# Input activation loads regrouped by token half and column half, with a semaphore for each load and the matching waits on TensorE and ScalarE

A Trainium2 kernel in raw Bass, reviewed for correctness before it was run.

## The reference

~~~python
import math
import jax, jax.numpy as jnp
from jax import lax
import numpy as np
D_MODEL = 1024
BATCH = 1
SEQ = 1024
DEPTH = 1
CHUNK = 64
HEAD_DIM = 64
SB_HEADS = D_MODEL // 4 // HEAD_DIM
SB_WIDTH = SB_HEADS * HEAD_DIM
SB_BLOCK = 128
LRU_WIDTH = D_MODEL // 2
LRU_BLOCKS = 8
LRU_BLOCK_DIM = LRU_WIDTH // LRU_BLOCKS
LRU_C = 8.0
CONV_WIDTH = 4
SWA_HEADS = D_MODEL // 4 // HEAD_DIM
SWA_KV_HEADS = 2
SWA_GROUP = SWA_HEADS // SWA_KV_HEADS
SWA_WIDTH = SWA_HEADS * HEAD_DIM
SWA_KV_WIDTH = SWA_KV_HEADS * HEAD_DIM
WINDOW = 128
WINDOW_CHUNKS = WINDOW // CHUNK
REL_BUCKETS = 32
REL_MAX_DIST = 128
D_MIX = SB_WIDTH + LRU_WIDTH + SWA_WIDTH
D_IN = 3 * SB_WIDTH + 2 * LRU_WIDTH + SWA_WIDTH + 2 * SWA_KV_WIDTH
D_FF = 4 * D_MODEL
EPS = 1e-6
NEG_INF = -1e30
kernel_name = "hymba_style_sb_rglru_swa_encoder"
def rms_norm(x, g):
    xf = x.astype(jnp.float32)
    y = xf * lax.rsqrt(jnp.mean(xf * xf, axis=-1, keepdims=True) + EPS)
    return (y * g.astype(jnp.float32)).astype(x.dtype)
def stick_breaking_attention(q, k, v):
    B, S, H, Dh = q.shape
    nb = S // SB_BLOCK
    scale = 1.0 / math.sqrt(Dh)
    qb = q.reshape(B, nb, SB_BLOCK, H, Dh).transpose(1, 0, 3, 2, 4)
    kf = k.transpose(0, 2, 1, 3)
    vf = v.transpose(0, 2, 1, 3)
    kpos = jnp.arange(S)
    def block(args):
        qi, bi = args
        z = jnp.einsum('bhqd,bhkd->bhqk', qi, kf).astype(jnp.float32) * scale
        qpos = bi * SB_BLOCK + jnp.arange(SB_BLOCK)
        before = kpos[None, :] < qpos[:, None]
        log_beta = jax.nn.log_sigmoid(z)
        log_1m = jnp.where(before, jax.nn.log_sigmoid(-z), 0.0)
        tail = lax.cumsum(log_1m, axis=3, reverse=True) - log_1m
        w = jnp.where(before, jnp.exp(log_beta + tail), 0.0)
        return jnp.einsum('bhqk,bhkd->bhqd', w.astype(vf.dtype), vf)
    out = lax.map(block, (qb, jnp.arange(nb)))
    return out.transpose(1, 0, 3, 2, 4).reshape(B, S, H * Dh)
def causal_depthwise_conv(x, w, b):
    C = x.shape[-1]
    y = lax.conv_general_dilated(
        x, w[:, None, :].astype(x.dtype), window_strides=(1,),
        padding=[(CONV_WIDTH - 1, 0)], dimension_numbers=('NWC', 'WIO', 'NWC'),
        feature_group_count=C)
    return y + b
def rg_lru(x, w_a, b_a, w_x, b_x, lam):
    B, S, C = x.shape
    xb = x.reshape(B, S, LRU_BLOCKS, LRU_BLOCK_DIM)
    r = jax.nn.sigmoid(jnp.einsum('bsnc,ncd->bsnd', xb, w_a).reshape(B, S, C) + b_a)
    i = jax.nn.sigmoid(jnp.einsum('bsnc,ncd->bsnd', xb, w_x).reshape(B, S, C) + b_x)
    log_a = -LRU_C * r.astype(jnp.float32) * jax.nn.softplus(-lam.astype(jnp.float32))
    a = jnp.exp(log_a)
    u = jnp.sqrt(-jnp.expm1(2.0 * log_a)) * (i * x).astype(jnp.float32)
    def combine(left, right):
        a1, b1 = left
        a2, b2 = right
        return a1 * a2, a2 * b1 + b2
    _, h = lax.associative_scan(combine, (a, u), axis=1)
    return h.astype(x.dtype)
def t5_bucket(rel):
    nb = REL_BUCKETS // 2
    max_exact = nb // 2
    ret = jnp.where(rel > 0, nb, 0)
    n = jnp.abs(rel)
    large = max_exact + (jnp.log(jnp.maximum(n, 1).astype(jnp.float32) / max_exact)
                         / math.log(REL_MAX_DIST / max_exact) * (nb - max_exact)).astype(jnp.int32)
    large = jnp.minimum(large, nb - 1)
    return ret + jnp.where(n < max_exact, n, large)
def relative_bias_band(rel_bias):
    qi = jnp.arange(CHUNK)[:, None]
    kj = jnp.arange(WINDOW)[None, :]
    rel = kj - (WINDOW_CHUNKS - 1) * CHUNK - qi
    return jnp.transpose(rel_bias[t5_bucket(rel)], (2, 0, 1)).astype(jnp.float32)
def sliding_window_sink_attention(q, k, v, sinks, bias_band):
    B, S, Hq, Dh = q.shape
    nC = S // CHUNK
    scale = 1.0 / math.sqrt(Dh)
    qc = q.reshape(B, nC, CHUNK, SWA_KV_HEADS, SWA_GROUP, Dh)
    def band(t):
        tc = t.reshape(B, nC, CHUNK, SWA_KV_HEADS, Dh)
        parts = [jnp.pad(tc, ((0, 0), (shift, 0), (0, 0), (0, 0), (0, 0)))[:, :nC]
                 for shift in reversed(range(WINDOW_CHUNKS))]
        return jnp.concatenate(parts, axis=2)
    kb, vb = band(k), band(v)
    cidx = jnp.arange(nC)[:, None]
    shift = WINDOW_CHUNKS - 1 - jnp.arange(WINDOW)[None, :] // CHUNK
    valid = cidx >= shift
    s = jnp.einsum('bcqhgd,bckhd->bhgcqk', qc, kb).astype(jnp.float32) * scale
    s = s + bias_band.reshape(SWA_KV_HEADS, SWA_GROUP, 1, CHUNK, WINDOW)
    s = jnp.where(valid[None, None, None, :, None, :], s, NEG_INF)
    sink = sinks.astype(jnp.float32).reshape(SWA_KV_HEADS, SWA_GROUP, 1, 1, 1)
    m = jnp.maximum(jnp.max(s, axis=-1, keepdims=True), sink)
    p = jnp.exp(s - m)
    w = p / (jnp.sum(p, axis=-1, keepdims=True) + jnp.exp(sink - m))
    o = jnp.einsum('bhgcqk,bckhd->bcqhgd', w.astype(vb.dtype), vb)
    return o.reshape(B, S, Hq * Dh)
def setup_inputs(seed: int = 0) -> dict:
    key = jax.random.key(seed)
    ks = jax.random.split(key, 20)
    f32 = jnp.float32
    L = DEPTH
    def nrm(k, shape, scale):
        return jax.random.normal(k, shape, f32) * scale
    def gain(k, shape):
        return 1.0 + 0.05 * jax.random.normal(k, shape, f32)
    a0 = jax.random.uniform(ks[10], (L, LRU_WIDTH), f32, 0.9, 0.999)
    return {
        "x": jax.random.normal(ks[0], (BATCH, SEQ, D_MODEL), f32),
        "g_pre_mix": gain(ks[1], (L, D_MODEL)),
        "w_in": nrm(ks[2], (L, D_MODEL, D_IN), D_MODEL ** -0.5),
        "conv_w": nrm(ks[3], (L, CONV_WIDTH, LRU_WIDTH), CONV_WIDTH ** -0.5),
        "conv_b": nrm(ks[4], (L, LRU_WIDTH), 0.01),
        "lru_wa": nrm(ks[5], (L, LRU_BLOCKS, LRU_BLOCK_DIM, LRU_BLOCK_DIM), LRU_BLOCK_DIM ** -0.5),
        "lru_ba": nrm(ks[6], (L, LRU_WIDTH), 0.01),
        "lru_wx": nrm(ks[7], (L, LRU_BLOCKS, LRU_BLOCK_DIM, LRU_BLOCK_DIM), LRU_BLOCK_DIM ** -0.5),
        "lru_bx": nrm(ks[8], (L, LRU_WIDTH), 0.01),
        "lru_lambda": jnp.log(a0) - jnp.log1p(-a0),
        "swa_sinks": nrm(ks[9], (L, SWA_HEADS), 0.5),
        "rel_bias": nrm(ks[11], (REL_BUCKETS, SWA_HEADS), 0.5),
        "g_group": gain(ks[12], (L, D_MIX)),
        "w_out": nrm(ks[13], (L, D_MIX, D_MODEL), D_MIX ** -0.5),
        "g_post_mix": gain(ks[14], (L, D_MODEL)),
        "g_pre_mlp": gain(ks[15], (L, D_MODEL)),
        "w_ff_in": nrm(ks[16], (L, D_MODEL, D_FF), D_MODEL ** -0.5),
        "w_ff_out": nrm(ks[17], (L, D_FF, D_MODEL), D_FF ** -0.5),
        "g_post_mlp": gain(ks[18], (L, D_MODEL)),
    }
def reference(x, g_pre_mix, w_in, conv_w, conv_b, lru_wa, lru_ba, lru_wx, lru_bx,
              lru_lambda, swa_sinks, rel_bias, g_group, w_out, g_post_mix,
              g_pre_mlp, w_ff_in, w_ff_out, g_post_mlp):
    B, S, _ = x.shape
    sizes = [SB_WIDTH, SB_WIDTH, SB_WIDTH, LRU_WIDTH, LRU_WIDTH,
             SWA_WIDTH, SWA_KV_WIDTH, SWA_KV_WIDTH]
    split_idx = [int(i) for i in np.cumsum(sizes)[:-1]]
    g_cuts = [SB_WIDTH, SB_WIDTH + LRU_WIDTH]
    bias_band = relative_bias_band(rel_bias)
    h = x
    for l in range(DEPTH):
        u = rms_norm(h, g_pre_mix[l])
        proj = jnp.einsum('bsd,de->bse', u, w_in[l])
        sq, sk, sv, rx, rg, cq, ck, cv = jnp.split(proj, split_idx, axis=-1)
        o_a = stick_breaking_attention(
            sq.reshape(B, S, SB_HEADS, HEAD_DIM),
            sk.reshape(B, S, SB_HEADS, HEAD_DIM),
            sv.reshape(B, S, SB_HEADS, HEAD_DIM))
        xc = causal_depthwise_conv(rx, conv_w[l], conv_b[l])
        o_b = rg_lru(xc, lru_wa[l], lru_ba[l], lru_wx[l], lru_bx[l], lru_lambda[l]) \
            * jax.nn.gelu(rg)
        o_c = sliding_window_sink_attention(
            cq.reshape(B, S, SWA_HEADS, HEAD_DIM),
            ck.reshape(B, S, SWA_KV_HEADS, HEAD_DIM),
            cv.reshape(B, S, SWA_KV_HEADS, HEAD_DIM),
            swa_sinks[l], bias_band)
        ga, gb, gc = jnp.split(g_group[l], g_cuts)
        mixed = jnp.concatenate(
            [rms_norm(o_a, ga), rms_norm(o_b, gb), rms_norm(o_c, gc)], axis=-1)
        y = jnp.einsum('bse,ed->bsd', mixed, w_out[l])
        h = h + rms_norm(y, g_post_mix[l])
        u = rms_norm(h, g_pre_mlp[l])
        f = jnp.square(jax.nn.relu(jnp.einsum('bsd,df->bsf', u, w_ff_in[l])))
        y = jnp.einsum('bsf,fd->bsd', f, w_ff_out[l])
        h = h + rms_norm(y, g_post_mlp[l])
    return h
_drawn_inputs = setup_inputs
def setup_inputs(seed=0):
    import zlib
    import numpy as np
    out = dict(_drawn_inputs(seed))
    spreads = {}
    factors = {'lru_ba': 41.591, 'lru_bx': 29.392, 'swa_sinks': 200.0}
    for name, (base, spread) in spreads.items():
        noise = np.random.default_rng([zlib.crc32(name.encode()), seed]).standard_normal(out[name].shape)
        drawn = base * np.exp(spread * noise) if base else spread * noise
        out[name] = __import__('jax').numpy.asarray(drawn.astype(out[name].dtype))
    for name, factor in factors.items():
        out[name] = (out[name] * factor).astype(out[name].dtype)
    return out
~~~

## The kernel before

This version passed the check below.

Parts that the change does not touch are left out, as marked.

~~~python
import math
from contextlib import ExitStack
import numpy as np
import concourse.bass as bass
from concourse import mybir
F32 = mybir.dt.float32
F32R = mybir.dt.float32r
U32 = mybir.dt.uint32
ALU = mybir.AluOpType
ACT = mybir.ActivationFunctionType
AX_X = mybir.AxisListType.X
P = 128
BANK = 512
S = 1024
D = 1024
HEAD = 64
CHUNK = 64
DFF = 4 * D
LRU_TILES = 4
EPS = 1e-6
NEG_INF = -1e30
SIGN = 0x80000000
LRU_C = 8.0
CONV_WIDTH = 4
SCALE = 1.0 / math.sqrt(HEAD)
GELU_C = 2.0 * math.sqrt(2.0 / math.pi)
TOK = S // P
KD = D // P
HALVES = S // BANK
GRANULE = 256
IN_COLS = [768, 1024, 1280, 1536, 0, 256, 512, 1792, 2048]
N_IN = len(IN_COLS)
OUT_K = 4
N_OUT = 4
FILL_BANKS = 13
FF_STEP = 512
N_STEPS = DFF // FF_STEP
G0 = N_IN + N_OUT
REL_BUCKETS = 32
REL_SPAN = 3 * CHUNK - 1
# ... lines 41 to 48 left out
def encoder_layer(nc, x, g_pre_mix, w_in, conv_w, conv_b, lru_wa, lru_ba, lru_wx, lru_bx,
                  lru_lambda, swa_sinks, rel_bias, g_group, w_out, g_post_mix, g_pre_mlp,
                  w_ff_in, w_ff_out, g_post_mlp, onehot, out):
    h_dram = nc.dram_tensor("h_spill", [S, D], F32, kind="Internal").ap()
    rel_dram = nc.dram_tensor("rel_row", [4, REL_SPAN + 1], F32, kind="Internal").ap()
    with ExitStack() as ctx:
        K = 1024
        base = (nc.sbuf_base + 31) // 32 * 32
        ACT_AT, W_AT, STAGE_AT, Y_AT, X_AT, WORK_AT, CONST_AT = (
# ... lines 58 to 66 left out
        def sem(name):
            return ctx.enter_context(nc.semaphore(name))
# ... lines 69 to 72 left out
        cvshift = at("cvshift", [P, TOK, P], ACT_AT + 12 * K)
        sb_e = at("sb_e", [P, 2, 2, BANK], ACT_AT + 16 * K)
        sb_l = at("sb_l", [P, 2, 2, BANK], ACT_AT + 24 * K)
        sb_w = at("sb_w", [P, 2, 2, BANK], ACT_AT + 32 * K)
        sb_carry = at("sb_carry", [P, 2, BANK], X_AT + 32 * K)
        neg_tri = at("neg_tri", [P, P], X_AT + 36 * K)
        neg_ones = at("neg_ones", [P, P], X_AT + 36 * K + 512)
# ... lines 80 to 92 left out
        y_gained = at("y_gained", [P, TOK, D], X_AT)
        relu = at("relu", [P, 2, S], X_AT + 32 * K)
        work = at("work", [P, 6, S], WORK_AT)
        f_sq = at("f_sq", [P, 2, S], WORK_AT)
        ident = const("ident", P)
        ones = const("ones", 1)
        rs_row = const("rs_row", S)
        bias_band = const("bias_band", 4 * P)
        g_pre_mix_c = const("g_pre_mix_c", KD)
        g_pre_mlp_c = const("g_pre_mlp_c", KD)
        g_group_c = const("g_group_c", KD)
        conv_w_c = const("conv_w_c", CONV_WIDTH * LRU_TILES)
        conv_b_c = const("conv_b_c", LRU_TILES)
        ba_c = const("ba_c", LRU_TILES)
        bx_c = const("bx_c", LRU_TILES)
        lam_c = const("lam_c", LRU_TILES)
        lam_t = const("lam_t", LRU_TILES)
        decay_c = const("decay_c", LRU_TILES)
        neg_decay_c = const("neg_decay_c", LRU_TILES)
        sink_c = const("sink_c", 4)
        rel_c = const("rel_c", 4)
        eps_c = const("eps_c", 1)
        sumsq = const("sumsq", TOK)
        var = const("var", 3 * TOK)
        ln_var = const("ln_var", 3 * TOK)
        rs0 = const("rs0", 3 * TOK)
        rs_t = const("rs_t", 3 * TOK)
        rstd = const("rstd", 3 * TOK)
        m_row = const("m_row", 2 * TOK)
        sink_e = const("sink_e", 2 * TOK)
        den = const("den", 2 * TOK)
        assert cursor[0] <= nc.sbuf_top
        gate_w = work[:, 5, :].rearrange("p (m c f) -> p m c f", m=2, c=LRU_TILES)
        onehot_c = work[0:REL_BUCKETS, 0, 0:REL_SPAN + 1]
        rel_row = work[0:4, 1, 0:REL_SPAN + 1]
        flip = work[0:CHUNK, 3, 0:P]
        rel_slide = work[0:CHUNK, 2, 0:4 * P].rearrange("p (h k) -> p h k", h=4)
        ps = ctx.enter_context(nc.psum_tensor("ps", [P, 8, BANK], F32))
        x_loaded = [sem(f"x_loaded{i}") for i in range(2)]
        gain_loaded, consts_loaded = sem("gain_loaded"), sem("consts_loaded")
        stage_loaded = [sem(f"stage_loaded{i}") for i in range(2)]
        w_hi_ready, w_lo_ready = sem("w_hi_ready"), sem("w_lo_ready")
        tables_ready, flip_ready = sem("tables_ready"), sem("flip_ready")
        gate_w_zero, gate_w_loaded = sem("gate_w_zero"), sem("gate_w_loaded")
        rel_summed, rel_copied, rel_stored, rel_back = (
            sem("rel_summed"), sem("rel_copied"), sem("rel_stored"), sem("rel_back"))
        band_ready, band_copied = sem("band_ready"), sem("band_copied")
        lam_abs, lam_ln, lam_done = sem("lam_abs"), sem("lam_ln"), sem("lam_done")
        sumsq_ready, rs0_ready, rstd_ready = (
            sem("sumsq_ready"), sem("rs0_ready"), sem("rstd_ready"))
        rs_spread, rs_row_ready, eps_ready = (
            sem("rs_spread"), sem("rs_row_ready"), sem("eps_ready"))
        xt_ready, u_hi_ready, u_lo_ready = (
            sem("xt_ready"), sem("u_hi_ready"), sem("u_lo_ready"))
        proj_ready, proj_copied = sem("proj_ready"), sem("proj_copied")
        conv_ready, gates_ready, gate_sig = (
            sem("conv_ready"), sem("gates_ready"), sem("gate_sig"))
        gelu_poly, gelu_sig, gelu_used = sem("gelu_poly"), sem("gelu_sig"), sem("gelu_used")
        decay_ready, one_minus, root_ready, lru_done = (
            sem("decay_ready"), sem("one_minus"), sem("root_ready"), sem("lru_done"))
        v_turned, v_copied, cv_shifted = sem("v_turned"), sem("v_copied"), sem("cv_shifted")
        win_scores, win_max, win_exp, win_probs = (
            sem("win_scores"), sem("win_max"), sem("win_exp"), sem("win_probs"))
        win_turned, win_pt, win_out, win_copied = (
            sem("win_turned"), sem("win_pt"), sem("win_out"), sem("win_copied"))
        z_ready, z_abs, sp_ln, log_raw, log_masked = (
            sem("z_ready"), sem("z_abs"), sem("sp_ln"), sem("log_raw"), sem("log_masked"))
        carry_ready, carry_copied, carry_added = (
            sem("carry_ready"), sem("carry_copied"), sem("carry_added"))
        expo_ready, w_raw, w_masked, pv_done, o_copied = (
            sem("expo_ready"), sem("w_raw"), sem("w_masked"),
            sem("pv_done"), sem("o_copied"))
        sq_summed = sem("sq_summed")
        grp_sq, grp_sum, grp_var, grp_rs0, mix_hi, mix_lo = (
            sem("grp_sq"), sem("grp_sum"), sem("grp_var"), sem("grp_rs0"),
            sem("mix_hi"), sem("mix_lo"))
        y_ready, y_added = sem("y_ready"), sem("y_added")
# ... lines 170 to 196 left out
        TILE_SETS = ((0, 1), (2, 3), (4, 5), (6,), (7,))
        N_SETS = len(TILE_SETS)
        GROUPS = ((2, 3, 4, 5), (6, 7), (0, 1))
# ... lines 200 to 216 left out
        SB = [(p, half, j, max(0, P * j - BANK * half))
# ... lines 218 to 225 left out
        def diagonal(s):
            return SB[s][2] * P >= SB[s][1] * BANK
        def masked(eng, s, raw, on_diagonal):
            if diagonal(s):
# ... lines 230 to 236 left out
        FILL = [([], []) for _ in SB]
        FILL_FROM = 4
        N_EARLY = 0
        k = 0
        for s in range(FILL_FROM, len(SB)):
            for slot in range(2):
                for _ in range(2 if slot == 0 or s % 3 else 1):
                    if slot and k == 0 or N_EARLY == FILL_BANKS:
                        break
                    FILL[s][slot].append((N_EARLY, k))
                    k = (k + 1) % OUT_K
                    if k == 0:
                        N_EARLY += 1
                        break
        assert k == 0
        def bank_out(n):
            return 5 if n < N_EARLY else 4 + n % 4
        def early(s):
            return sum(k == OUT_K - 1 for slots in FILL[:s] for slot in slots for _, k in slot)
        MIX_STEPS = (8, 10)
        SPLIT_STEP = next((s for s in range(len(SB)) if early(s) >= TOK), len(SB))
        @block.sync
        def _(sp):
            def half_granule(dst, src, piece, slot):
                if not (isinstance(piece, int) and piece < 2):
                    sp.wait_ge(w_lo_ready, piece - 1)
                sp.dma_start(dst, src).then_inc(stage_loaded[slot], 16)
            def load_in(g, w, col):
                for s in range(2):
                    half_granule(stage[:, s, :].rearrange("p (k n) -> p k n", k=4),
                                 w[BANK * s:BANK * (s + 1), bass.ds(col, GRANULE)]
                                 .rearrange("(k p) n -> p k n", p=P), 2 * g + s, s)
            def load_out(g, w, rows, col):
                for s in range(2):
                    half_granule(stage[:, s, :].rearrange("p (k n) -> p k n", k=2),
                                 w[bass.ds(rows[s], 2 * P), col:col + BANK]
                                 .rearrange("(k p) n -> p k n", p=P), 2 * g + s, s)
            for half in range(2):
                for i in range(4 * half, 4 * half + 4):
                    sp.dma_start(y[:, i, :], x[0, P * i:P * (i + 1), :])\
                        .then_inc(x_loaded[half], 16)
                load_in(half, w_in[0], IN_COLS[half])
            sp.dma_start(onehot_c, onehot).then_inc(consts_loaded, 16)
            sp.dma_start(rel_c[0:REL_BUCKETS, :], rel_bias).then_inc(consts_loaded, 16)
            with nc.allow_non_contiguous_dma(reason="small vectors of one element a partition"):
                for dst, src in ((g_pre_mlp_c, g_pre_mlp), (g_group_c, g_group)):
                    sp.dma_start(dst[:, :], src[0].rearrange("(k p) -> p k", p=P))\
                        .then_inc(consts_loaded, 16)
                for dst, src in ((conv_b_c, conv_b), (ba_c, lru_ba), (bx_c, lru_bx),
                                 (lam_c, lru_lambda)):
                    sp.dma_start(dst[:, :], src[0].rearrange("(c p) -> p c", p=P))\
                        .then_inc(consts_loaded, 16)
                sp.dma_start(conv_w_c[:, :].rearrange("p (w c) -> p w c", w=CONV_WIDTH),
                              conv_w[0].rearrange("w (c p) -> p w c", p=P))\
                    .then_inc(consts_loaded, 16)
            sp.dma_start(sink_c[:, :], swa_sinks.partition_broadcast(P))\
                .then_inc(consts_loaded, 16)
            sp.wait_ge(gate_w_zero, 1)
            for m, w in enumerate((lru_wa, lru_wx)):
                for blk in range(2 * LRU_TILES):
                    r = HEAD * (blk % 2)
                    sp.dma_start(gate_w[r:r + HEAD, m, blk // 2, r:r + HEAD], w[0, blk])\
                        .then_inc(gate_w_loaded, 16)
            for g in range(2, N_IN):
                load_in(g, w_in[0], IN_COLS[g])
                if g == 2:
                    sp.wait_ge(rel_copied, 1)
                    sp.dma_start(rel_dram, rel_row).then_inc(rel_stored, 16)
                    sp.wait_ge(rel_stored, 16)
                    sliding = bass.AP(rel_dram.tensor, 0, [[1, CHUNK], [REL_SPAN + 1, 4], [1, P]])
                    sp.dma_start(rel_slide, sliding).then_inc(rel_back, 16)
            for n in range(2):
                load_out(N_IN + n, w_out[0], (2 * P, 4 * P), 512 * n)
            load_out(N_IN + 2, w_out[0], (0, 6 * P), 0)
            load_out(N_IN + 3, w_out[0], (0, 6 * P), 512)
            sp.wait_ge(expo_ready, len(SB))
            for i in range(4):
                sp.dma_start(x_again[:, i, :], x[0, P * i:P * (i + 1), :])\
                    .then_inc(xb_loaded[0], 16)
# ... lines 316 to 347 left out
        N_CONST_LOADS = 10
# ... lines 349 to 393 left out
                return nc.gpsimd.affine_select(out=t, in_=t, compare_op=ALU.is_gt, fill=0.0,
                                               base=0, pattern=[[0, 2], [1, P]],
                                               channel_multiplier=-1)
            def weights_mask(s):
                if diagonal(s):
                    b, c0 = s % 2, SB[s][3]
                    pool.wait_ge(w_raw, s + 1)
                    keep_before(sb_w[:, b, :, c0:c0 + P]).then_inc(w_masked, 1)
            for s, (p, half, j, c0) in enumerate(SB):
                if diagonal(s):
                    pool.wait_ge(log_raw, s + 1)
                    keep_before(sb_l[:, s % 2, :, c0:c0 + P]).then_inc(log_masked, 1)
                if s:
                    weights_mask(s - 1)
                if s == 1:
                    sum_squares(1, [work[:, 4, :], work[:, 5, :]])
            weights_mask(len(SB) - 1)
            sum_squares(2, [work[:, 4, :], work[:, 5, :]])
            pool.wait_ge(rows_loaded, 16)
            for i in range(TOK - 1):
                pool.wait_ge(y_added, banks_out(3) + 2 * (i + 1))
                nc.gpsimd.tensor_tensor(y_gained[:, i, :], y[:, i, :], work[:, 4, :], ALU.mult)\
                    .then_inc(y_gain_done, 1)
            pool.wait_ge(rows_loaded, 32)
            pool.wait_ge(hid_ready, 8 * N_STEPS)
            for i in range(TOK - 1):
                pool.wait_ge(y_added, Y0 + 16 * (N_STEPS - 1) + 8 + i + 1)
                nc.gpsimd.tensor_tensor(out_gained[:, i, :], y[:, i, :], work[:, 4, :], ALU.mult)\
                    .then_inc(out_gain_done, 1)
        @block.tensor
        def _(pe):
            def three_passes(dst, stat, mov, first, last):
                nc.tensor.matmul(dst, stat[0], mov[0], start=first, stop=False)
                nc.tensor.matmul(dst, stat[0], mov[1], start=False, stop=False)
                return nc.tensor.matmul(dst, stat[1], mov[0], start=False, stop=last)
            def turn_inputs(first, half, ks=range(KD)):
                for k in ks:
                    t = KD * half + k
                    if k == 0 and first == 0:
                        pe.wait_ge(x_loaded[half], 64)
                    elif k == 0:
                        pe.wait_ge(h_ready, 4 * (half + 1))
                    if t >= 4:
                        pe.wait_ge(u_lo_ready, first + t - 3)
                    elif first:
                        pe.wait_ge(y_added, Y0 - 3 + t)
                    for i in range(4):
                        mm = nc.tensor.transpose(ps[:, 4 + t % 4, P * i:P * (i + 1)],
                                                 y[:, 4 * half + i, P * k:P * (k + 1)], ident[:, :])
                    mm.then_inc(xt_ready, 1)
            def feature_major(slot, n, half, last_inc, first=None, g=None):
                whi, wlo = w_slot(w_hi, slot, "in"), w_slot(w_lo, slot, "in")
                for k in range(KD):
                    if first is not None:
                        pe.wait_ge(u_lo_ready, first + KD * half + k + 1)
                        if k % 4 == 0:
                            pe.wait_ge(w_lo_ready, 2 * g + k // 4 + 1)
                    cols = slice(P * n, P * (n + 1))
                    toks = slice(BANK * half, BANK * (half + 1))
                    mm = three_passes(ps[:, 2 * n + half, :],
                                      (whi[:, k, cols], wlo[:, k, cols]),
                                      (act_hi[:, k, toks], act_lo[:, k, toks]),
                                      k == 0, k == KD - 1)
                mm.then_inc(last_inc, 1)
            def first_granule(first, g, inc):
                turn_inputs(first, 0)
                feature_major(g % 2, 0, 0, inc, first, g)
                turn_inputs(first, 1, range(4))
                feature_major(g % 2, 1, 0, inc)
                turn_inputs(first, 1, range(4, KD))
                feature_major(g % 2, 0, 1, inc, first, g)
                pe.wait_ge(rstd_ready, 1 if first == 0 else 2 + N_SETS)
                if first == 0:
                    pe.wait_ge(tables_ready, 1)
                for i in range(TOK):
                    mm = nc.tensor.matmul(ps[:, 6 + i // 4, P * (i % 4):P * (i % 4 + 1)],
                                          rstd[:, i:i + 1].to_broadcast([P, P]), ident[:, :],
                                          start=True, stop=True)
                mm.then_inc(rs_spread, 1)
                feature_major(g % 2, 1, 1, inc)
            def token_major(slot, a_hi, a_lo, s, ks, bank, first=0, last=OUT_K - 1):
                whi, wlo = w_slot(w_hi, slot, "out"), w_slot(w_lo, slot, "out")
                for k in ks:
                    toks = slice(P * s, P * (s + 1))
                    mm = three_passes(ps[:, bank, :],
                                      (a_hi[:, k, toks], a_lo[:, k, toks]),
                                      (whi[:, k, :], wlo[:, k, :]), k == first, k == last)
                return mm
            pe.wait_ge(flip_ready, 1)
            def gates(c):
# ... lines 484 to 489 left out
                for m in range(2):
                    for half in range(HALVES):
                        mm = nc.tensor.matmul(ps[:, 4 + 2 * m + half, :], gate_w[:, m, c, :],
                                              work[:, 0, BANK * half:BANK * (half + 1)],
                                              start=True, stop=True)
                mm.then_inc(gates_ready, 1)
# ... lines 496 to 532 left out
            def window_scores(h):
                kv, qt = h // 2, cq_t[h % 2]
                rows = slice(HEAD * kv, HEAD * (kv + 1))
                b = 2 * (h % 2)
                if h == 0:
# ... lines 538 to 577 left out
            def scores(s):
# ... lines 579 to 583 left out
                for a in range(2):
                    rows = slice(HEAD * a, HEAD * (a + 1))
                    mm = nc.tensor.matmul(ps[:, 2 * (s % 2) + a, c0:],
                                          sk_t[p][rows, P * j:P * (j + 1)],
                                          sq_t[p][rows, BANK * half + c0:BANK * (half + 1)],
                                          start=True, stop=False, skip_group_check=True)
                mm.then_inc(z_ready, 1)
# ... lines 591 to 638 left out
            def recurrent_out(n, ks=range(OUT_K)):
                g, s = divmod(n, TOK)
                if s == 0 and ks[0] == 0:
                    pe.wait_ge(w_lo_ready, 2 * (N_IN + g + 1))
                if ks[0]:
# ... lines 644 to 678 left out
            for g in range(2, N_OUT):
                slot = (N_IN + g) % 2
                pe.wait_ge(w_lo_ready, 2 * (N_IN + g + 1))
                for s in range(TOK):
# ... lines 683 to 685 left out
                    for i, k in enumerate((2, 0)):
                        pe.wait_ge(mix_lo, 6 + 2 * i)
                        pe.wait_ge(y_added, n + i - 3)
                        token_major(slot, act_hi, act_lo, s, (k, k + 1), bank_out(n + i),
                                    first=k, last=k + 1).then_inc(y_ready, 1)
                    if g == 2 and s == 0:
                        group_sums(2, 0, work[:, 4, :])
            def mlp_step(q, first):
                for a in range(2):
                    g = G0 + 4 * q + a
                    if first and a == 0:
                        first_granule(2 * KD, G0, hid_ready)
                        continue
# ... lines 699 to 727 left out
        def _(act):
# ... lines 729 to 740 left out
            def squares(i, junk):
# ... lines 742 to 744 left out
                nc.scalar.activation(junk, y[:, i, :], ACT.Square,
                                     accum_out=sumsq[:, i:i + 1]).then_inc(sumsq_ready, 1)
            def first_rsqrt(cols, used):
                act.wait_ge(sumsq_ready, n_squares[0])
                if used:
                    act.wait_ge(rs0_ready, used)
                    act.wait_ge(rstd_ready, used)
                after(nc.scalar.activation(ln_var[:, cols], sumsq[:, cols], ACT.Ln,
                                           scale=1.0 / D, bias=eps_c[:, :]))
                nc.scalar.activation(rs0[:, cols], ln_var[:, cols], ACT.Exp, scale=-0.5)\
                    .then_inc(rs0_ready, 1)
            def spread_copy():
                act.wait_ge(rs_spread, spread_copy.n)
                nc.scalar.copy(rs_row[:, :], ps[:, 6:8, :].rearrange("p b n -> p (b n)"))\
                    .then_inc(rs_row_ready, 1)
                spread_copy.n += 1
            spread_copy.n = 1
            def group_rsqrt(grp):
                cols = slice(TOK * grp, TOK * (grp + 1))
                act.wait_ge(grp_var, grp + 1)
                after(nc.scalar.activation(ln_var[:, cols], var[:, cols], ACT.Ln))
                nc.scalar.activation(rs0[:, cols], ln_var[:, cols], ACT.Exp, scale=-0.5)\
                    .then_inc(grp_rs0, 1)
            def round_inputs(first, half, gain, ks=range(KD)):
                for k in ks:
                    t = first + KD * half + k
                    act.wait_ge(xt_ready, t + 1)
                    nc.scalar.activation(act_hi[:, k, BANK * half:BANK * (half + 1)],
                                         ps[:, 4 + t % 4, :], ACT.Copy, scale=gain[:, k:k + 1])\
                        .then_inc(u_hi_ready, 1)
            with nc.allow_non_contiguous_dma(reason="one element a partition"):
                act.dma_start(g_pre_mix_c[:, :], g_pre_mix[0].rearrange("(k p) -> p k", p=P))\
                    .then_inc(gain_loaded, 16)
            nc.scalar.preload_act_table_set("natural_log_exp_and_others")
            act.wait_ge(gain_loaded, 16)
            round_inputs(0, 0, g_pre_mix_c)
            split_hi(0, 0)
            act.wait_ge(eps_ready, 1)
            for i in range(4):
                squares(i, work[:, 4, :])
            act.wait_ge(x_loaded[1], 64)
            for i in range(4, TOK):
                squares(i, work[:, 4, :])
            first_rsqrt(slice(0, TOK), 0)
            act.wait_ge(lam_abs, 1)
            after(nc.scalar.activation(lam_t[:, :], lam_t[:, :], ACT.Exp))
            nc.scalar.activation(lam_t[:, :], lam_t[:, :], ACT.Ln, bias=1.0).then_inc(lam_ln, 1)
            round_inputs(0, 1, g_pre_mix_c)
            spread_copy()
            split_hi(1, 1)
            def recurrent(c):
                a, b, cc, dd, poly = (work[:, 0, :], xr[:, c, :], work[:, 1, :], work[:, 2, :],
                                      work[:, 4, :])
                act.wait_ge(gates_ready, c + 1)
                nc.scalar.activation(b, ps[:, 4:6, :], ACT.Sigmoid,
                                     bias=ba_c[:, c:c + 1]).then_inc(gate_sig, 1)
                if c:
                    act.wait_ge(lru_done, c)
                else:
                    act.wait_ge(band_copied, 1)
                    act.wait_ge(lam_done, 1)
                nc.scalar.activation(cc, ps[:, 6:8, :], ACT.Sigmoid,
                                     bias=bx_c[:, c:c + 1]).then_inc(gate_sig, 1)
                act.wait_ge(gelu_poly, c + 1)
                nc.scalar.activation(poly, poly, ACT.Sigmoid, scale=GELU_C).then_inc(gelu_sig, 1)
                act.wait_ge(gate_sig, 2 * c + 2)
                nc.scalar.activation(dd, b, ACT.Tanh, scale=decay_c[:, c:c + 1])\
                    .then_inc(decay_ready, 1)
                act.wait_ge(decay_ready, 2 * c + 1)
                nc.scalar.activation(b, b, ACT.Exp, scale=neg_decay_c[:, c:c + 1])\
                    .then_inc(decay_ready, 1)
                act.wait_ge(one_minus, c + 1)
                nc.scalar.activation(dd, dd, ACT.Sqrt).then_inc(root_ready, 1)
            for g in range(N_IN):
                if g == 1:
                    act.wait_ge(rel_summed, 1)
                    nc.scalar.copy(rel_row, ps[0:4, 4, 0:REL_SPAN + 1]).then_inc(rel_copied, 1)
                if g == 2:
                    act.wait_ge(band_ready, 1)
# ... lines 824 to 879 left out
            def output_copy(s):
                p, half = SB[s][:2]
                act.wait_ge(pv_done, s + 1)
                nc.scalar.copy(o_t[p][:, BANK * half:BANK * (half + 1)], ps[:, 4, :])\
                    .then_inc(o_copied, 1)
            for s in range(len(SB)):
# ... lines 886 to 892 left out
                if not first_of_chain(s):
# ... lines 894 to 897 left out
                    nc.scalar.copy(sb_carry[:, :, c1:], ps[:, 6:8, c1:]).then_inc(carry_copied, 1)
                if s >= 2 and last_of_chain(s - 2):
                    output_copy(s - 2)
                if s == 1:
# ... lines 902 to 923 left out
            for j, tiles in enumerate(TILE_SETS):
                act.wait_ge(y_added, banks_out(3) + 2 * (tiles[-1] + 1))
                for i in tiles:
                    squares(i, work[:, 5, :])
                first_rsqrt(slice(tiles[0], tiles[-1] + 1), 1)
            act.wait_ge(y_ready, Y0)
            for half, ks, tiles in ((0, range(4), (0, 1)), (0, range(4, KD), (2, 3)),
                                    (1, range(4), (4, 5, 6, 7)), (1, range(4, KD), ())):
                round_inputs(2 * KD, half, g_pre_mlp_c, ks)
                for i in tiles:
                    act.wait_ge(h_ready, i + 1)
                    squares(i, work[:, 5, :])
                if tiles and tiles[-1] == TOK - 1:
                    first_rsqrt(slice(0, TOK), 1 + N_SETS)
            spread_copy()
            def hidden(q, n):
# ... lines 940 to 959 left out
            for j, tiles in enumerate(TILE_SETS):
                act.wait_ge(y_added, Y0 + 16 * (N_STEPS - 1) + 8 + tiles[-1] + 1)
                for i in tiles:
                    squares(i, work[:, 5, :])
                first_rsqrt(slice(tiles[0], tiles[-1] + 1), 2 + N_SETS)
        @block.vector
        def _(dve):
# ... lines 967 to 971 left out
            def split_lo(g, slot):
                for s in range(2):
                    dve.wait_ge(w_hi_ready, 2 * g + s + 1)
                    cols = slice(1024 * s, 1024 * (s + 1))
                    nc.vector.tensor_tensor(w_lo[:, slot, cols], stage[:, s, :],
                                            w_hi[:, slot, cols].bitcast(F32), ALU.subtract)\
                        .then_inc(w_lo_ready, 1)
            def newton(cols):
                v, r0, t, r = var[:, cols], rs0[:, cols], rs_t[:, cols], rstd[:, cols]
                after(nc.vector.tensor_tensor(t, r0, r0, ALU.mult))
                after(nc.vector.tensor_tensor(t, t, v, ALU.mult))
                after(nc.vector.tensor_scalar(t, t, -0.5, 1.5, ALU.mult, ALU.add))
                return nc.vector.tensor_tensor(r, r0, t, ALU.mult)
            def rsqrt(cols, ready):
                dve.wait_ge(rs0_ready, ready)
                after(nc.vector.tensor_scalar(var[:, cols], sumsq[:, cols], 1.0 / D, EPS,
                                              ALU.mult, ALU.add))
                newton(cols).then_inc(rstd_ready, 1)
                dve.wait_ge(rstd_ready, ready)
            def group_variance(grp, bank):
                cols = slice(TOK * grp, TOK * (grp + 1))
                dve.wait_ge(grp_sum, grp + 1)
                nc.vector.tensor_scalar(var[:, cols], ps[:, bank, 0:TOK],
                                        1.0 / (P * len(GROUPS[grp])), EPS, ALU.mult, ALU.add)\
                    .then_inc(grp_var, 1)
            def group_rsqrt(grp):
                dve.wait_ge(grp_rs0, grp + 1)
                after(newton(slice(TOK * grp, TOK * (grp + 1))))
            def rest_inputs(first, half, gain, ks=range(KD)):
                for k in ks:
                    t = first + KD * half + k
                    dve.wait_ge(u_hi_ready, t + 1)
                    toks = slice(BANK * half, BANK * (half + 1))
                    nc.vector.scalar_tensor_tensor(
                        out=act_lo[:, k, toks], in0=ps[:, 4 + t % 4, :], scalar=gain[:, k:k + 1],
# ... lines 1007 to 1014 left out
            after(nc.vector.tensor_scalar(decay_c[:, :], lam_c[:, :], -1.0, 0.0, ALU.mult, ALU.max))
            rsqrt(slice(0, TOK), 1)
            dve.wait_ge(lam_ln, 1)
            after(nc.vector.tensor_tensor(decay_c[:, :], decay_c[:, :], lam_t[:, :], ALU.add))
# ... lines 1019 to 1061 left out
            def copy_scaled(g, half, n):
                dve.wait_ge(proj_ready, 4 * g + 2 * half + n + 1)
                toks = slice(BANK * half, BANK * (half + 1))
                src = ps[:, 2 * n + half, :]
                scale = SCALE if g in (4, 7) else 1.0
                if g < 7 or g == 8:
                    parts = [(proj_tile(g, n)[:, toks], slice(0, P))]
                else:
                    rows = slice(HEAD * n, HEAD * (n + 1))
                    parts = [(cq_t[0][rows, toks], slice(0, HEAD)),
                             (cq_t[1][rows, toks], slice(HEAD, P))]
                for dst, rows in parts:
                    ins = nc.vector.scalar_tensor_tensor(out=dst, in0=src[rows, :], scalar=scale,
# ... lines 1075 to 1153 left out
            def recurrent_row(n):
                g, s = divmod(n, TOK)
                dve.wait_ge(y_ready, n + 1)
                dst = (y_early if s < 4 else y)[:, s, BANK * g:BANK * (g + 1)]
                nc.vector.tensor_scalar(dst, ps[:, bank_out(n), :], rstd[:, s:s + 1], None,
                                        ALU.mult).then_inc(y_added, 1)
# ... lines 1160 to 1202 left out
            def gain_last(gained, row):
                after(nc.vector.tensor_tensor(gained[:, TOK - 1, :], y[:, TOK - 1, :], row,
                                              ALU.mult))
            def norm_set(j, first, gained, gain_done, residual, inc):
                tiles = TILE_SETS[j]
                rsqrt(slice(tiles[0], tiles[-1] + 1), first + j)
                for i in tiles:
                    if i < TOK - 1:
# ... lines 1211 to 1222 left out
            for g in range(2, N_OUT):
                cols = slice(BANK * (g % 2), BANK * (g % 2 + 1))
                for s in range(TOK):
                    for grp in (1, 2):
                        n = banks_out(g) + 2 * s + grp - 1
                        dve.wait_ge(y_ready, n + 1)
                        if grp == 2 or s >= 4:
                            dve.wait_ge(y_added, n)
                        if g == 2 and s == 0 and grp == 2:
                            group_variance(2, 0)
                            group_rsqrt(2)
                        nc.vector.scalar_tensor_tensor(
                            out=y[:, s, cols], in0=ps[:, bank_out(n), :],
                            scalar=rstd[:, TOK * grp + s:TOK * grp + s + 1],
                            in1=(y_early if grp == 1 and s < 4 else y)[:, s, cols],
                            op0=ALU.mult, op1=ALU.add).then_inc(y_added, 1)
                    if g == 3 and s % 2 and s > 1:
                        norm_mix(s // 2 - 1)
                    if g == 3 and s == 0:
                        split_lo(G0, G0 % 2)
                if g == 2:
# ... lines 1244 to 1251 left out
            rest_inputs(2 * KD, 1, g_pre_mlp_c, range(4))
            rsqrt(slice(0, TOK), 2 + N_SETS)
            rest_inputs(2 * KD, 1, g_pre_mlp_c, range(4, KD))
            dve.wait_ge(rs_row_ready, 2)
            dve.wait_ge(h_stored, 16 * TOK)
            def hidden(q, n, start):
                b = n % 2
                dve.wait_ge(hid_ready, 8 * q + 4 * (n // 2) + 3 + n % 2)
                if not (start and n < 2):
                    dve.wait_ge(hid_hi, 4 * q + n - 1)
                    dve.wait_ge(hid_lo, 4 * q + n - 1)
# ... lines 1263 to 1273 left out
            def add_y(q, c, s, start):
                cols = slice(BANK * c, BANK * (c + 1))
                dve.wait_ge(y_ready, Y0 + 16 * q + 8 * c + s + 1)
                if start:
                    nc.vector.tensor_copy(y[:, s, cols], ps[:, 4 + s % 4, :])\
                        .then_inc(y_added, 1)
                else:
                    nc.vector.tensor_tensor(y[:, s, cols], ps[:, 4 + s % 4, :], y[:, s, cols],
                                            ALU.add).then_inc(y_added, 1)
            def mlp_step(q, start=False, last=False):
# ... lines 1284 to 1295 left out
                for s in range(TOK):
                    add_y(q, 1, s, start)
                    if last and s == 3:
                        dve.wait_ge(h_loaded, 16)
                    if last and s % 2 and s > 1:
                        norm_out(s // 2 - 1)
            mlp_step(0, start=True)
# ... lines 1303 to 1310 left out
INPUTS = ["x", "g_pre_mix", "w_in", "conv_w", "conv_b", "lru_wa", "lru_ba", "lru_wx", "lru_bx",
          "lru_lambda", "swa_sinks", "rel_bias", "g_group", "w_out", "g_post_mix", "g_pre_mlp",
          "w_ff_in", "w_ff_out", "g_post_mlp"]
def kernel(**inputs):
# ... lines 1315 to 1318 left out
    for name in [*INPUTS, "onehot"]:
        a = bucket_onehot() if name == "onehot" else np.ascontiguousarray(inputs[name])
        arrays[f"in_{name}"] = a
        args.append(nc.dram_tensor(f"in_{name}", a.shape, mybir.dt.from_np(a.dtype),
                                   kind="ExternalInput").ap())
    out = nc.dram_tensor("out", (1, S, D), F32, kind="ExternalOutput").ap()
# ... lines 1325 to 1328 left out
~~~

## The change

The eight row-tile loads of `x` become four larger loads. Each covers four token tiles and one 512-column half, and each has its own semaphore. The transposes of feature tiles 0 to 3 can then start once the first column half has landed, while the second is still in flight. ScalarE's sums of squares read whole rows, so they wait for both column halves of their token half.

~~~diff
--- before.py
+++ after.py
@@ -127,9 +127,9 @@
         rel_row = work[0:4, 1, 0:REL_SPAN + 1]
         flip = work[0:CHUNK, 3, 0:P]
         rel_slide = work[0:CHUNK, 2, 0:4 * P].rearrange("p (h k) -> p h k", h=4)
         ps = ctx.enter_context(nc.psum_tensor("ps", [P, 8, BANK], F32))
-        x_loaded = [sem(f"x_loaded{i}") for i in range(2)]
+        x_loaded = [sem(f"x_loaded{i}") for i in range(4)]
         gain_loaded, consts_loaded = sem("gain_loaded"), sem("consts_loaded")
         stage_loaded = [sem(f"stage_loaded{i}") for i in range(2)]
         w_hi_ready, w_lo_ready = sem("w_hi_ready"), sem("w_lo_ready")
         tables_ready, flip_ready = sem("tables_ready"), sem("flip_ready")
@@ -271,11 +271,13 @@
                     half_granule(stage[:, s, :].rearrange("p (k n) -> p k n", k=2),
                                  w[bass.ds(rows[s], 2 * P), col:col + BANK]
                                  .rearrange("(k p) n -> p k n", p=P), 2 * g + s, s)
             for half in range(2):
-                for i in range(4 * half, 4 * half + 4):
-                    sp.dma_start(y[:, i, :], x[0, P * i:P * (i + 1), :])\
-                        .then_inc(x_loaded[half], 16)
+                for c in range(2):
+                    cols = slice(BANK * c, BANK * (c + 1))
+                    sp.dma_start(y[:, 4 * half:4 * half + 4, cols],
+                                 x[0, BANK * half:BANK * (half + 1), cols]
+                                 .rearrange("(i p) d -> p i d", p=P)).then_inc(x_loaded[2 * half + c], 16)
                 load_in(half, w_in[0], IN_COLS[half])
             sp.dma_start(onehot_c, onehot).then_inc(consts_loaded, 16)
             sp.dma_start(rel_c[0:REL_BUCKETS, :], rel_bias).then_inc(consts_loaded, 16)
             with nc.allow_non_contiguous_dma(reason="small vectors of one element a partition"):
@@ -428,10 +430,10 @@
                 return nc.tensor.matmul(dst, stat[1], mov[0], start=False, stop=last)
             def turn_inputs(first, half, ks=range(KD)):
                 for k in ks:
                     t = KD * half + k
-                    if k == 0 and first == 0:
-                        pe.wait_ge(x_loaded[half], 64)
+                    if k % 4 == 0 and first == 0:
+                        pe.wait_ge(x_loaded[2 * half + k // 4], 16)
                     elif k == 0:
                         pe.wait_ge(h_ready, 4 * (half + 1))
                     if t >= 4:
                         pe.wait_ge(u_lo_ready, first + t - 3)
@@ -779,11 +781,14 @@
             act.wait_ge(gain_loaded, 16)
             round_inputs(0, 0, g_pre_mix_c)
             split_hi(0, 0)
             act.wait_ge(eps_ready, 1)
+            for c in range(2):
+                act.wait_ge(x_loaded[c], 16)
             for i in range(4):
                 squares(i, work[:, 4, :])
-            act.wait_ge(x_loaded[1], 64)
+            for c in range(2):
+                act.wait_ge(x_loaded[2 + c], 16)
             for i in range(4, TOK):
                 squares(i, work[:, 4, :])
             first_rsqrt(slice(0, TOK), 0)
             act.wait_ge(lam_abs, 1)
~~~

## The check

The check is the build for the chip, then a run in the instruction-level simulator with its race detector on. The run must end, and the outputs must be finite and agree with the reference within bounds. The ways it can end:

A. it passes
B. a data race: two accesses to the same memory (SBUF, PSUM or DRAM) that nothing orders, a PSUM bank conflict among them
C. a semaphore race: a wait that different increments can meet, or an increment or clear that is not ordered with a wait and can change what the wait sees
D. deadlock or hang: instructions wait on each other for ever, whether the build finds the cycle, the simulator stops, or the run times out
E. NaN or inf turns up in an output or on the way
F. wrong values: finite, but they differ from the reference by more than the check allows
G. a read of memory that was never written or still holds another tile's data, or an access out of bounds
H. the build refuses the kernel: no space, an operand or instruction that the hardware rules do not allow, or a check of the builder such as low-precision accumulation
I. the chip stops the program with an error

## The review, before the run

**Placement of the data.** The destination `y[:, 4 * half:4 * half + 4, cols]` has shape [128, 4, 512]. The source is 512 rows by 512 columns, rearranged as `"(i p) d -> p i d"` with p=128. Row 512·half + 128·i + p therefore lands in partition p, tile 4·half + i, which is the old layout. Over half and c in {0, 1}, the four loads cover all 8 tiles and 1024 columns exactly once. The last dimension is a contiguous 2 KiB run and dim 0 walks partitions, the same form that `load_in` already uses. Shapes and dtypes match.

**Increments against waits.** `x_loaded` now has indices 0 to 3. Index 2·half + c receives exactly one increment of 16, and every visible wait on it is for 16. No two loads share a semaphore, so a partial count from one load cannot meet another's wait. No visible line still waits for 64. A leftover wait in the omitted lines would hang, but the visible uses form a complete set.

**TensorE reads of `y`.** Transpose k reads columns 128·k to 128·k+127. Tiles k=0..3 stay in columns 0..511 and k=4..7 in 512..1023. The wait fires at `k % 4 == 0 and first == 0` on `x_loaded[2 * half + k // 4]`:
- Half 0 runs all of `range(KD)` and waits on index 0 at k=0, then on index 1 at k=4.
- Half 1 is split into `range(4)` and `range(4, KD)`. The first call waits on index 2, and the second begins at k=4 and waits on index 3.

For the MLP call, `first` is 16. The first condition is false and `elif k == 0` still takes the `h_ready` wait. At k=4 no load wait is needed there.

**ScalarE reads of `y`.** `squares(i, ...)` reads a full row. Indices 0 and 1 are waited on before tiles 0 to 3, and indices 2 and 3 before tiles 4 to 7. The first pair is redundant, since `round_inputs(0, 0, ...)` already followed eight transposes, but it is harmless.

**Deadlock.** SP issues both half-0 loads, the granule-0 weights and both half-1 loads with no wait between them. The first SP wait is piece 2, for `w_lo_ready` ≥ 1. That needs ScalarE's `split_hi(0, 0)`, which needs only half 0 to be transposed and rounded. Half 1's loads are already issued, so no cycle appears.

**Reuse of `y`.** Later writers of `y` follow the projections. `rs_spread` comes after the last half-1 transpose, and `rstd` comes after all the squares. TensorE has by then waited on all four loads, so no later write can overtake a load.

**PSUM, numerics and resources.** The banks `4 + t % 4` and their `u_lo_ready` waits are unchanged. The arithmetic and its order are unchanged. Two extra semaphores are small against the 256 on the core, of which some are reserved. The new Python names `c` and `cols` are local to their block functions and shadow nothing visible.

**Least trusted place.** While TensorE reads columns 0..511 of tiles 0 to 3, the second load is writing columns 512..1023 of the same tiles. The bytes are disjoint but interleaved by tile. A detector that compared only the lowest and highest address would report a race. One that follows the access pattern sees none, and the hardware has no conflict. The two loads of one half may also be in flight together, and they are disjoint in the same way.

Chances: A 91%, B 4%, C 1%, D 2%, E 0.3%, F 0.5%, G 0.5%, H 0.5%, I 0.2%.

Forecast: A

## The result

The version passed the check.

## An earlier try

An earlier version of this change failed with a semaphore race:

~~~text
SemaphoreRace: PE (I-497) waits for semaphore $100 x_loaded0 >= 16, which can be met by SP (I-107) (incremented it to 16) and also by SP (I-108) (incremented it to 32): on hardware the wait may pass after either.
~~~

From that version to this one:

~~~diff
--- before.py
+++ after.py
@@ -122,19 +122,19 @@
         sink_e = const("sink_e", 2 * TOK)
         den = const("den", 2 * TOK)
         assert cursor[0] <= nc.sbuf_top
         gate_w = work[:, 5, :].rearrange("p (m c f) -> p m c f", m=2, c=LRU_TILES)
         onehot_c = work[0:REL_BUCKETS, 0, 0:REL_SPAN + 1]
         rel_row = work[0:4, 1, 0:REL_SPAN + 1]
         flip = work[0:CHUNK, 3, 0:P]
         rel_slide = work[0:CHUNK, 2, 0:4 * P].rearrange("p (h k) -> p h k", h=4)
         ps = ctx.enter_context(nc.psum_tensor("ps", [P, 8, BANK], F32))
-        x_loaded = [sem(f"x_loaded{i}") for i in range(2)]
+        x_loaded = [sem(f"x_loaded{i}") for i in range(4)]
         gain_loaded, consts_loaded = sem("gain_loaded"), sem("consts_loaded")
         stage_loaded = [sem(f"stage_loaded{i}") for i in range(2)]
         w_hi_ready, w_lo_ready = sem("w_hi_ready"), sem("w_lo_ready")
         tables_ready, flip_ready = sem("tables_ready"), sem("flip_ready")
         gate_w_zero, gate_w_loaded = sem("gate_w_zero"), sem("gate_w_loaded")
         rel_summed, rel_copied, rel_stored, rel_back = (
             sem("rel_summed"), sem("rel_copied"), sem("rel_stored"), sem("rel_back"))
         band_ready, band_copied = sem("band_ready"), sem("band_copied")
         lam_abs, lam_ln, lam_done = sem("lam_abs"), sem("lam_ln"), sem("lam_done")
@@ -270,19 +270,19 @@
                 for s in range(2):
                     half_granule(stage[:, s, :].rearrange("p (k n) -> p k n", k=2),
                                  w[bass.ds(rows[s], 2 * P), col:col + BANK]
                                  .rearrange("(k p) n -> p k n", p=P), 2 * g + s, s)
             for half in range(2):
                 for c in range(2):
                     cols = slice(BANK * c, BANK * (c + 1))
                     sp.dma_start(y[:, 4 * half:4 * half + 4, cols],
                                  x[0, BANK * half:BANK * (half + 1), cols]
-                                 .rearrange("(i p) d -> p i d", p=P)).then_inc(x_loaded[half], 16)
+                                 .rearrange("(i p) d -> p i d", p=P)).then_inc(x_loaded[2 * half + c], 16)
                 load_in(half, w_in[0], IN_COLS[half])
             sp.dma_start(onehot_c, onehot).then_inc(consts_loaded, 16)
             sp.dma_start(rel_c[0:REL_BUCKETS, :], rel_bias).then_inc(consts_loaded, 16)
             with nc.allow_non_contiguous_dma(reason="small vectors of one element a partition"):
                 for dst, src in ((g_pre_mlp_c, g_pre_mlp), (g_group_c, g_group)):
                     sp.dma_start(dst[:, :], src[0].rearrange("(k p) -> p k", p=P))\
                         .then_inc(consts_loaded, 16)
                 for dst, src in ((conv_b_c, conv_b), (ba_c, lru_ba), (bx_c, lru_bx),
                                  (lam_c, lru_lambda)):
@@ -426,19 +426,19 @@
         def _(pe):
             def three_passes(dst, stat, mov, first, last):
                 nc.tensor.matmul(dst, stat[0], mov[0], start=first, stop=False)
                 nc.tensor.matmul(dst, stat[0], mov[1], start=False, stop=False)
                 return nc.tensor.matmul(dst, stat[1], mov[0], start=False, stop=last)
             def turn_inputs(first, half, ks=range(KD)):
                 for k in ks:
                     t = KD * half + k
                     if k % 4 == 0 and first == 0:
-                        pe.wait_ge(x_loaded[half], 16 * (k // 4 + 1))
+                        pe.wait_ge(x_loaded[2 * half + k // 4], 16)
                     elif k == 0:
                         pe.wait_ge(h_ready, 4 * (half + 1))
                     if t >= 4:
                         pe.wait_ge(u_lo_ready, first + t - 3)
                     elif first:
                         pe.wait_ge(y_added, Y0 - 3 + t)
                     for i in range(4):
                         mm = nc.tensor.transpose(ps[:, 4 + t % 4, P * i:P * (i + 1)],
                                                  y[:, 4 * half + i, P * k:P * (k + 1)], ident[:, :])
@@ -776,22 +776,24 @@
                         .then_inc(u_hi_ready, 1)
             with nc.allow_non_contiguous_dma(reason="one element a partition"):
                 act.dma_start(g_pre_mix_c[:, :], g_pre_mix[0].rearrange("(k p) -> p k", p=P))\
                     .then_inc(gain_loaded, 16)
             nc.scalar.preload_act_table_set("natural_log_exp_and_others")
             act.wait_ge(gain_loaded, 16)
             round_inputs(0, 0, g_pre_mix_c)
             split_hi(0, 0)
             act.wait_ge(eps_ready, 1)
-            act.wait_ge(x_loaded[0], 32)
+            for c in range(2):
+                act.wait_ge(x_loaded[c], 16)
             for i in range(4):
                 squares(i, work[:, 4, :])
-            act.wait_ge(x_loaded[1], 32)
+            for c in range(2):
+                act.wait_ge(x_loaded[2 + c], 16)
             for i in range(4, TOK):
                 squares(i, work[:, 4, :])
             first_rsqrt(slice(0, TOK), 0)
             act.wait_ge(lam_abs, 1)
             after(nc.scalar.activation(lam_t[:, :], lam_t[:, :], ACT.Exp))
             nc.scalar.activation(lam_t[:, :], lam_t[:, :], ACT.Ln, bias=1.0).then_inc(lam_ln, 1)
             round_inputs(0, 1, g_pre_mix_c)
             spread_copy()
             split_hi(1, 1)
~~~

## Which parts matter

Each of these was run through the same check:

- the change without its part at lines 131 to 131 (from `x_loaded = [sem(f"x_loaded{i}") for i in range(2)]`) of the kernel before: was refused by the build ("IndexError: list index out of range /   line 1330, in kernel: encoder_layer(nc, *args, out) /   line 258, in encoder_layer: @block.sync")
- the change without its part at lines 275 to 277 (from `for i in range(4 * half, 4 * half + 4):`) of the kernel before: failed with a semaphore race ("SemaphoreRace: PE (I-501) waits for semaphore $100 x_loaded0 >= 16, which can be met by SP (I-107) (incremented it to 16) and also by SP (I-108) (incremented it to 32): on hardware the wait may pass after either.")
- the change without its part at lines 783 to 785 (from `for i in range(4):`) of the kernel before: deadlocked ("DeadlockException: Deadlock detected! / simulate(): machine quiescent with 45 timeline(s) still parked — deadlock: /   core 0 I-145: parked on SemWait { wait: SyncWait { sync_type: semaphore, id: 109, ant_name: Some("w_lo_ready"), wait_mode: sem_ge_imm, wait_value: Some(3), wait_reg: None }, receive_overhead_ns: 0 }")

## Why

**One semaphore for each load.** The four loads of `x` increment `x_loaded[2 * half + c]` by 16 once each, and every visible wait on those four is `>= 16`. Each wait can therefore be met by only one increment.

The earlier try is the small slip. It used `x_loaded[half]` for both column halves and waited for `16 * (k // 4 + 1)`. The tool refused it because `x_loaded0 >= 16` "can be met by SP (I-107) (incremented it to 16) and also by SP (I-108) (incremented it to 32)". The Trainium skill's page "DMA: Bandwidth & Descriptors" gives the reason: up to 16 DMA engines finish independently and each adds 1, so two transfers in flight can fill a count together before either has landed. TensorE could then have transposed columns that had not arrived.

The version before the change also shared a semaphore, among four row loads. Its only visible waits were for 64, the total of all four, so the order of arrival did not matter. A wait for part of a shared total is what changed.

**Loads and waits must change together.** With the old load loop kept, four loads again increment `x_loaded[half]`, and the run fails with the same race on `x_loaded0 >= 16`. With only two semaphores declared, the build stops with `list index out of range`.

**ScalarE.** Tiles 4 to 7 are squared before `round_inputs(0, 1, g_pre_mix_c)`, so nothing visible earlier on ScalarE orders those reads after the half-1 loads. The waits on `x_loaded[2 + c]` do so, for both column halves, because `squares` reads `y[:, i, :]` whole.

With the old ScalarE lines kept, the run deadlocks. `act.wait_ge(x_loaded[1], 64)` stands between the two groups of squares, and `x_loaded[1]` now reaches only 16. In code order `split_hi(1, 1)` comes later on ScalarE. SP's `load_in` for g = 2 starts with piece 4, which waits for `w_lo_ready` at 3. DVE's `split_lo` supplies that count only after `w_hi_ready` reaches 3. SP thus waits on DVE, and DVE on a ScalarE that never moves. The printed parked wait, `w_lo_ready` with `wait_value: Some(3)`, fits this. That it belongs to SP is inferred from the piece count.

The waits on `x_loaded[0]` and `x_loaded[1]` before tiles 0 to 3 look redundant. `round_inputs(0, 0, g_pre_mix_c)` has already waited on `xt_ready` up to 8, and TensorE's k = 4 transposes wait on `x_loaded[1]`. Dropping only that pair was not run.

**TensorE.** Transpose k reads columns 128·k to 128·k + 127. The wait at `k % 4 == 0` takes index `2 * half + k // 4`, so k = 0 to 3 rely on column half 0 and k = 4 to 7 on column half 1. The split calls `range(4)` and `range(4, KD)` for half 1 each begin at such a k. A wait at k = 0 only would leave k = 4 to 7 of half 0 unordered with that half's second load in the visible code (not run). In half 1 the `u_lo_ready` wait at k = 4 already needs `round_inputs(0, 1, g_pre_mix_c)`, which follows ScalarE's waits on both half-1 loads. For the later call, `first` is 16 and the `h_ready` wait stays.

**Disjoint bytes in flight.** While TensorE reads columns 0 to 511, the second load may be writing columns 512 to 1023 of the same tiles. The race detector accepted this.

**Layout.** `"(i p) d -> p i d"` puts row 512·half + 128·i + p in partition p of tile 4·half + i, as before. The agreement with the reference supports this.

**Not settled.** No run shows whether the change saves time. Leaving out the TensorE wait alone was not run.

## On a chip

A simulator pass does not show what the chip gains from the finer loads; nothing shown measures that. The order itself should carry over, since the skill's DMA page states that the full 16 on a semaphore means all of the transfer's data has landed, and in the visible code each of these four semaphores serves one load.

## The review in hindsight

The forecast was right. The deciding step was "Index 2·half + c receives exactly one increment of 16, and every visible wait on it is for 16. No two loads share a semaphore". The earlier try failed on exactly the point which that step closes.

The remark on a leftover wait, "would hang, but the visible uses form a complete set", named the right kind of failure. The run that kept `act.wait_ge(x_loaded[1], 64)` deadlocked.

The place named as least trusted, disjoint columns of the same tiles read and written at once, was worked out correctly, and the detector raised nothing there. The note that the first pair of ScalarE waits is redundant follows from `xt_ready`, though no run tested it alone.

## What to carry to other kernels

When a wait for the total of several transfers is turned into waits for parts of it, give each part its own semaphore: a count shared by transfers in flight does not say which one has landed. Change the declaration, the increments and the waits on every engine together, since one wait left at a total that its semaphore no longer reaches parks its engine and any that wait on it. For each reader, check which of the new pieces its bytes span, and wait for all of them.
